# A change to a kernel

A Trainium2 kernel in raw Bass. Each change is traced through the code before it is run; then its result is given, and at the end why.

## The inputs

From the reference program:

~~~python
D_MODEL = 1024
BATCH = 1
SEQ = 128
DEPTH = 1
DEC_BATCH = 1
DEC_SEQ = 2048
PAST_LEN = 128
GRID_W = 64
D_MIX = D_MODEL
D_RNN = D_MIX // 2
D_HY = D_MIX - D_RNN
N_RNN_HEADS = 8
RNN_HEAD_DIM = D_RNN // N_RNN_HEADS
RG_CONV_W = 4
RG_C = 8.0
HY_CONV_W = 3
HY_ORDER = 2
HY_BANDS = 16
HY_EMB = 1 + 2 * HY_BANDS
HY_FH = 64
HY_DECAY_TARGET = 1e-2
HY_DECAY_PCT_SHORT = 0.3
HY_DECAY_PCT_LONG = 1.5
D_FF = ((8 * D_MODEL // 3 + 127) // 128) * 128
FFN_CONV_W = 3
D_IN = 2 * D_RNN + 3 * D_HY
N_MOD = 6
EPS = 1e-6
kernel_name = 'hymba_rglru_hyena_prefix_dit_step'
~~~

The reference program's inputs, by name, type and shape:

~~~text
x_prompt: float32 [1, 128, 1024]
x_sample: float32 [1, 2048, 1024]
state_rglru: float32 [1, 1, 2, 512]
c: float32 [1, 1024]
c_ctx: float32 [1024]
w_ada: float32 [1, 1024, 6144]
b_ada: float32 [1, 6144]
g_norm1: float32 [1, 1024]
g_norm2: float32 [1, 1024]
w_in: float32 [1, 1024, 2560]
rg_conv_w: float32 [1, 4, 512]
rg_conv_b: float32 [1, 512]
rg_gate_w: float32 [1, 2, 2, 8, 64, 64]
rg_gate_b: float32 [1, 2, 2, 512]
rg_a: float32 [1, 2, 512]
hy_conv_w: float32 [1, 3, 1536]
hy_conv_b: float32 [1, 1536]
hf_w1: float32 [1, 33, 64]
hf_b1: float32 [1, 64]
hf_w2: float32 [1, 64, 64]
hf_b2: float32 [1, 64]
hf_w3: float32 [1, 64, 2048]
hf_freq: float32 [1, 2, 64]
hy_bias: float32 [1, 2, 512]
g_rnn_out: float32 [1, 512]
g_hy_out: float32 [1, 512]
w_out: float32 [1, 1024, 1024]
w_up: float32 [1, 1024, 5632]
ffn_conv_w: float32 [1, 3, 3, 2816]
ffn_conv_b: float32 [1, 2816]
w_down: float32 [1, 2816, 1024]
g_final: float32 [1024]
~~~

## The kernel

This version passes the check below. Parts that the changes do not touch are left out, as marked.

~~~python
import math
from contextlib import ExitStack
import numpy as np
import concourse.bass as bass
from concourse import mybir
from concourse.alu_op_type import AluOpType as ALU
F32 = mybir.dt.float32
F32R = mybir.dt.float32r
ACT = mybir.ActivationFunctionType
P = 128
D_MODEL = 1024
KM = D_MODEL // P
SEQ_LAT, SEQ_CTX = 2048, 128
T = SEQ_LAT + SEQ_CTX
# ... lines 15 to 17 left out
CT = D_RNN // P
D_FF = 2816
KF = D_FF // P
HY_BANDS = 16
HY_EMB = 1 + 2 * HY_BANDS
HY_FH = 64
# ... lines 24 to 27 left out
N_IN = 5 * CT
# ... lines 29 to 32 left out
TT = T // P
POS_LAT, POS_CTX = 2 * SEQ_LAT, 2 * SEQ_CTX
POS = POS_LAT + POS_CTX
# ... lines 36 to 50 left out
LATE_PER_TURN = LATE_TILES // (2 * CT)
# ... lines 52 to 59 left out
    def __init__(self, engine, sem, start=0):
        self.engine, self.sem, self.start, self.n = engine, sem, start, 0
# ... lines 62 to 80 left out
def weight_split(nc, pool, wb, n, u, first=False, free=None):
# ... lines 82 to 92 left out
def in_proj(nc, sem, d, keep):
    with ExitStack() as ctx:
        def sb(name, shape, dt=F32):
            return ctx.enter_context(nc.sbuf_tensor(name, shape, dt))
# ... lines 97 to 110 left out
        with ExitStack() as lent:
            def borrowed(name, shape):
                return lent.enter_context(nc.sbuf_tensor(name, shape, F32))
# ... lines 114 to 148 left out
        gate_mm, gate_done, decay_done, root_done, gated, x_gated = (sem("rg_" + q) for q in (
            "gate_mm", "gate_done", "decay_done", "root_done", "gated", "x_gated"))
        weighed, input_ready, scanned, state_done, summed, out_ready = (sem("rg_" + q) for q in (
            "weighed", "input_ready", "scanned", "state_done", "summed", "out_ready"))
        params, ident, mod, act_c = (keep[q] for q in ("params", "ident", "mod", "act_c"))
# ... lines 154 to 170 left out
        flat = [(layer, b - lag * layer) for b in range(npos + lag) for layer in range(2) if 0 <= b - lag * layer < npos]
# ... lines 172 to 768 left out
                    unit(n)
# ... lines 770 to 821 stand in the diff
        wada, ada_rows = sb("wada_late", [P, 2, KM, P]), sb("ada_rows", [P, P])
        conv_bank = ctx.enter_context(nc.psum_tensor("conv_bank", [P, 4, 512], F32))
        filter_bank = ctx.enter_context(nc.psum_tensor("filter_bank", [P, 3, 512], F32))
        ctx_bank = ctx.enter_context(nc.psum_tensor("ctx_bank", [P, 512], F32)).rearrange("p (r c) -> p r c", r=2)
        ada_sums, ada_turned = ctx_bank[:, 1, 0:P], ctx_bank[:, 1, P:P + 2]
# ... lines 827 to 832 stand in the diff
        swap_ready, cross_ready, slots_ready = sem("swap_ready"), sem("cross_ready"), sem("slots_ready")
        re_ready, im_step = sem("filter_re_ready"), sem("filter_im_step")
        biased, ctx_step, ctx_biased, ctx_copied = (sem(q) for q in ("hy_biased", "ctx_step", "ctx_biased", "ctx_copied"))
# ... lines 836 to 850 stand in the diff
                def load_filter_inputs(ct):
                    sp.dma_start(decay[:], d["decay"][ct]).then_inc(decay_loaded, 16)
                    sp.dma_start(w3[:], d["mlp_w3"][ct]).then_inc(w3_loaded, 16)
                def load_ada(c):
                    if c >= 2:
# ... lines 856 to 864 stand in the diff
                    sp.dma_start(gates[:], d["pre"][ct + (1 + order) * CT]).then_inc(gates_loaded, 16)
                def wait_for_turn(turn):
                    sp.wait_ge(out["back2"], turn * 4 + 8)
# ... lines 868 to 900 stand in the diff
            @block.tensor
            def _(pe):
                def batch(stage, j, ct, order, turn, f_turn):
                    if (stage, j) in CONV_CHAIN:
                        at = CONV_CHAIN.index((stage, j))
                        bank = conv_bank[:, at % 4, :]
# ... lines 907 to 916 stand in the diff
                                pe.wait_ge(re_ready, f_turn * 9 + (jb + 2))
                        elif turn is not None:
                            pe.wait_ge(out[before], f_turn * 8 + (jb - 7))
                            if before == "f_second":
# ... lines 921 to 994 stand in the diff
                            pe.wait_ge(v_loaded, ct * 16 + 16)
                        else:
                            pe.wait_ge(out["ctx_back"], turn + 1)
                        pe.wait_ge(out["ctx_filter"], turn + 1)
                        last = pe.transpose(ctx_bank[:, 0, :P], (v, z)[order][:, CTX_AT:T], ident[:])
                    elif stage == "ctx_forward":
                        pe.wait_ge(out["ctx_turn"], turn + 1)
                        for part in range(2):
                            last = pe.matmul(ctx_bank[:, 0, P * part:P * part + P], ctx_fwd[:, 0, part], ctx_rows[:],
                                             start=True, stop=True)
                    elif stage == "ctx_back":
                        pe.wait_ge(out["ctx_forward"], turn + 1)
                        pe.wait_ge(out["ctx_taps"], turn + 1)
                        pe.wait_ge(out["ada_turn"], turn * LATE_PER_TURN + LATE_PER_TURN)
                        for part in range(2):
                            last = pe.matmul(ctx_bank[:, 1, :P], ctx_y[:, part], ctx_inv[:, part],
                                             start=(part == 0), stop=(part == 1))
                    elif stage == "ctx_taps":
                        if turn is not None:
                            pe.wait_ge(out["ctx_back"], turn + 1)
                        for half in range(2):
                            last = pe.matmul(ctx_bank[:, 1, P * half:P * half + P],
                                             hidden[:, POS_LAT + half * P:POS_LAT + half * P + P],
                                             w3[:, f_order(order, turn)], start=True, stop=True)
                    elif stage == "ctx_filter":
                        pe.wait_ge(out["ctx_taps"], f_turn + 1)
                        if turn is not None:
                            pe.wait_ge(ctx_biased, turn + 1)
                        else:
                            pe.wait_ge(tables_loaded, 16 * 4)
                        for part in range(2):
                            for half in range(2):
                                last = pe.matmul(ctx_bank[:, 0, P * part:P * part + P], ctx_fwd[:, half, part],
                                                 ctx_taps[:, half], start=(half == 0), stop=(half == 1))
                    elif stage == "ada":
                        pe.wait_ge(ada_loaded[j % 2], turn * 32 + (j // 2 * 16 + 16))
                        if j == 0:
                            pe.wait_ge(out["ctx_back"], turn + 1)
                            pe.wait_ge(out["ctx_taps"], taps_done(turn))
                        else:
                            pe.wait_ge(out["ada_turn"], turn * LATE_PER_TURN + j)
                        for k in range(KM):
                            group = k % 4
                            q = slice(COND_COLS * group, COND_COLS * group + COND_COLS)
                            last = pe.matmul(ada_sums[q], keep["act_c"][:, k], wada[:, j % 2, k],
                                             start=(k < 4), stop=(k >= 4))
# ... lines 1041 to 1046 stand in the diff
            def _(act):
                def batch(stage, j, ct, order, turn, f_turn):
                    at = CONV_CHAIN.index((stage, j)) if (stage, j) in CONV_CHAIN else 0
                    bank = conv_bank[:, at % 4, :]
# ... lines 1051 to 1070 stand in the diff
                            act.wait_ge(out["back2"], turn * 4 + 4)
                        if j >= 2:
                            act.wait_ge(slots_ready, turn * 8 + j - 1)
                        to = swapped[:, j % 2].rearrange("p q c -> p (q c)")
                        nc.scalar.activation(to[0:64], bank[64:128], ACT.Copy)
# ... lines 1076 to 1082 stand in the diff
                        to = f_re[:, 4 * j:4 * j + 4].rearrange("p q c -> p (q c)")
                        nc.scalar.activation(to[0:64], filtered[0:64], ACT.Copy)
                        last = nc.scalar.activation(to[64:128], filtered[0:64], ACT.Copy).then_inc(re_ready, 1)
                        if j == 0:
                            act.wait_ge(re_ready, f_turn * 9 + 1)
                            nc.scalar.activation(f_re[96:97, 0], filtered[96:97, 0:P], ACT.Copy).then_inc(re_ready, 1)
# ... lines 1089 to 1107 left out
            def _(pool):
                pool.sem_inc(out["back2"], 4)
                for name in finished:
                    pool.sem_clear(name)
                def batch(stage, j, ct, order, turn, f_turn):
                    if stage == "second":
                        if j == 0:
                            pool.wait_ge(out["f_second"], turn * 8 + 8)
                        pool.wait_ge(swap_ready, turn * 8 + j + 1)
                        nc.gpsimd.tensor_tensor(swapped[:, j % 2], swapped[:, j % 2], f_im[:, 4 * j:4 * j + 4],
                                                ALU.mult).then_inc(cross_ready, 1)
                    elif stage == "back2":
                        if j == 0:
                            pool.wait_ge(gates_loaded, turn * 16 + 16)
                        pool.wait_ge(biased, turn * 4 + j + 1)
                        at = slice(8 * j, 8 * j + 8)
                        view = lambda t: t.rearrange("p (m b) -> p m b", b=32)[:, :, at]
                        nc.gpsimd.tensor_tensor(view(z[:, :SEQ_LAT]), gated[:, j % 2].rearrange("p (m b) -> p m b", b=8),
                                                view(gates[:, :SEQ_LAT]), ALU.mult).then_inc(out[stage], 1)
                each_turn(pool, batch)
            @block.vector
            def _(dve):
                def batch(stage, j, ct, order, turn, f_turn):
                    at = CONV_CHAIN.index((stage, j)) if (stage, j) in CONV_CHAIN else 0
                    bank = conv_bank[:, at % 4, :]
# ... lines 1133 to 1150 stand in the diff
                        if j >= 2:
                            dve.wait_ge(out[stage], turn * 4 + j + 3)
                        nc.vector.scalar_tensor_tensor(
                            out=gated[:, j % 2].rearrange("p (m b) -> p m b", b=8),
# ... lines 1155 to 1172 stand in the diff
                        dve.wait_ge(mm[stage], f_turn * 8 + j + 1)
                        to = flat4(f_im[:, 4 * j:4 * j + 4])
# ... lines 1175 to 1209 left out
                    elif stage == "ada_turn":
                        dve.wait_ge(mm[stage], turn * LATE_PER_TURN + j + 1)
                        late = bass.ds(turn * LATE_PER_TURN + (ADA_EARLY // P + j), 1)
                        nc.vector.tensor_scalar(keep["mod"][:, late, :], ada_turned.unsqueeze(1),
# ... lines 1214 to 1220 stand in the diff
                gain = params[:, g0:g0 + KM].unsqueeze(2).broadcast_to([P, KM, 2])
                nc.vector.scalar_tensor_tensor(out=keep["scale2"][:], in0=keep["mod"][:, SCALE2:SCALE2 + KM, :],
                                               scalar=1.0, in1=gain, op0=ALU.add, op1=ALU.mult)
def taps_done(turn):
    return 2 * CT if isinstance(turn, int) and turn == 2 * CT - 1 else turn + 2
def f_order(order, turn):
    return 0 if turn is None else 1 - order
def f_ct(order, turn, ct):
    return 0 if turn is None else ct + order
# ... lines 1230 to 1235 left out
        last = pe.matmul(bank[:, n * P:n * P + P], column(n).broadcast_to([P, P]), ident[:], start=True, stop=True)
    return last
def out_and_up(nc, sem, d, keep, finished):
    pitch = GRID_W + 2
    with ExitStack() as ctx:
        def sb(name, shape, dt=F32):
            return ctx.enter_context(nc.sbuf_tensor(name, shape, dt))
# ... lines 1243 to 1248 left out
        xn = sb("normed", [P, 4, KM, P])
        columns_o, columns_x = sb("out_columns", [P, 2, 2]), sb("up_columns", [P, 1])
        banks = ctx.enter_context(nc.psum_tensor("out_up_banks", [P, 8, 512], F32))
        wb = weight_buffers(sb, sem, keep["zero"], "up")
        with ExitStack() as lent:
            def borrowed(name, shape, dt=F32):
                return lent.enter_context(nc.sbuf_tensor(name, shape, dt))
# ... lines 1256 to 1267 left out
        flat = h[:, :2 * row].rearrange("p (s n) -> p s n", n=row)
# ... lines 1269 to 1277 left out
        r_out, h_out, gated, added = (sem("out_" + q) for q in ("r_scaled", "h_added", "gated", "x_added"))
# ... lines 1279 to 1289 left out
        params, mod, ident, ones = (keep[q] for q in ("params", "mod", "ident", "ones"))
        shift, scale = mod[:, SHIFT2:SHIFT2 + KM, :], keep["scale2"]
        go0, fw0, fb0 = PARAMS["go"][0], PARAMS["ffn_w"][0], PARAMS["ffn_b"][0]
        taps = [(dy, dx) for dy in range(3) for dx in range(3)]
        def which(t):
# ... lines 1295 to 1302 left out
        def normed(t):
# ... lines 1304 to 1747 left out
def ffn_down(nc, sem, d, keep):
    with ExitStack() as ctx:
        def sb(name, shape, dt=F32):
            return ctx.enter_context(nc.sbuf_tensor(name, shape, dt))
# ... lines 1752 to 1756 left out
        gated = sb("down_gated", [P, 512])
        gate, gain = sb("down_gate", [P, D_MODEL]), sb("down_gain", [P, D_MODEL])
        column = sb("down_column", [P, 1])
        banks = ctx.enter_context(nc.psum_tensor("down_banks", [P, 8, 512], F32))
# ... lines 1761 to 1769 left out
        params, mod, ident = keep["params"], keep["mod"], keep["ident"]
# ... lines 1771 to 1790 left out
        with nc.Block() as block:
            @block.sync
            def _(sp):
# ... lines 1794 to 1807 left out
                def store(i):
# ... lines 1809 to 1830 left out
            def _(pe):
# ... lines 1832 to 1834 left out
                for n, (g, k) in enumerate(steps):
# ... lines 1836 to 1838 left out
                    for at, i in enumerate(DOWN_GROUPS[g]):
                        slot = i % 4
# ... lines 1841 to 1898 left out
            def _(dve):
# ... lines 1900 to 1946 left out
                        rstd(DOWN_GROUPS[g - 1][0] + k - 3)
# ... lines 1948 to 1963 stand in the diff
    back1 = np.zeros((32, 2, 64, 2, 64))
# ... lines 1965 to 1973 left out
    back1[0, 0, 32, 0], back1[0, 1, 32, 0] = 1, (-1.0) ** b
# ... lines 1975 to 1982 stand in the diff
        re = 2 * np.cos(2 * np.pi * a * k / 64) if k else np.ones(32)
# ... lines 1984 to 1990 stand in the diff
    w = unit_root(np.outer(n, k), 256)
    re, im = w.real.copy(), w.imag.copy()
# ... lines 1993 to 1998 left out
def filter_tables():
# ... lines 2000 to 2002 left out
    feats, decay = np.zeros((HY_EMB, POS), f32), np.zeros((CT, P, ROW_TILES, P), f32)
# ... lines 2004 to 2011 stand in the diff
        t = pos / f32(length - 1)
# ... lines 2013 to 2019 left out
def build(nc, d):
    with ExitStack() as ctx:
        def stage_semaphores():
            names, life = [], ExitStack()
            def sem(name):
                names.append(life.enter_context(nc.semaphore(name)))
                return names[-1]
            return sem, names, life
        keep = {name: ctx.enter_context(nc.sbuf_tensor(name, shape, F32)) for name, shape in (
# ... lines 2029 to 2032 left out
        keep["filled"] = ctx.enter_context(nc.semaphore("filled"))
        home_life = ExitStack()
        for name, shape in (("home", [P, 2 * POS]), ("w3", [P, 2, P]), ("f_first_t", [P, P])):
            keep[name] = home_life.enter_context(nc.sbuf_tensor(name, shape, F32))
        keep["hidden"], keep["decay"] = keep["home"][:, :POS], by_position(keep["home"][:, POS:])
        sem, first_names, first_life = stage_semaphores()
        in_proj(nc, sem, d, keep)
        sem, second_names, second_life = stage_semaphores()
# ... lines 2041 to 2043 left out
        sem, third_names, third_life = stage_semaphores()
        out_and_up(nc, sem, d, keep, second_names)
        second_life.close()
        sem, fourth_names, fourth_life = stage_semaphores()
# ... lines 2048 to 2055 left out
def units(w, order=None):
# ... lines 2057 to 2059 left out
def layout(x_prompt, x_sample, state_rglru, c, c_ctx, w_ada, b_ada, g_norm1, g_norm2, w_in, rg_conv_w, rg_conv_b,
# ... lines 2061 to 2076 left out
    first, filter_first, second, back1, back2 = latent_tables()
    ctx_forward, ctx_back = context_tables()
    feats, decay = filter_tables()
    up = units(w_up[0])
    arrays = {
# ... lines 2082 to 2094 left out
        "first_table": first.astype(f32), "filter_first_table": filter_first.astype(f32), "second_table": second.astype(f32), "back1_table": back1.astype(f32),
        "back2_table": back2.astype(f32), "ctx_forward_table": ctx_forward.astype(f32),
# ... lines 2097 to 2103 stand in the diff
    from concourse.bass_utils import run_bass_kernel_spmd
    nc = bacc.Bacc("TRN2", target_bir_lowering=False, num_devices=1, dynamic_dma_scratch_size=4096)
# ... lines 2106 to 2116 left out
~~~

## The check

Each version is built for the chip and then run in the instruction-level simulator with its race detector on. The run must end, and the outputs must be finite and agree with the reference within bounds. A version can fail by a data race, a semaphore race, a deadlock, NaN or inf, wrong values, a read of memory that it has not written, or a refusal by the build. The simulator fills memory that was never written with NaN and refuses most reads of bytes that still belong to an earlier tile.

## Change 1, to the kernel above

~~~diff
--- before.py
+++ after.py
@@ -770,52 +770,67 @@
 def interleave(*lists):
     keyed = [((i + 0.5) / len(x), n, i) for n, x in enumerate(lists) for i in range(len(x))]
     return [lists[n][i] for _, n, i in sorted(keyed)]
-CONV_FORWARD = ([("turn_rows", j) for j in range(4)] + [("first", j) for j in range(8)]
-                + [("turn_back", j) for j in range(8)] + [("second", j) for j in range(8)])
-CONV_BACK = ([("back1", j) for j in range(8)] + [("turn_pairs", j) for j in range(8)]
-             + [("back2", j) for j in range(4)])
+def moved(stages, *names):
+    out = []
+    for stage, j in stages:
+        out.append((stage, j))
+        if stage in names:
+            out.append((stage + "_send", j))
+            if j >= 2:
+                out.append((stage + "_fetch", j - 2))
+            if j == 7:
+                out += [(stage + "_fetch", 6), (stage + "_fetch", 7)]
+    return out
 def one_ahead(producer, consumer):
     return [(producer, 0)] + [x for j in range(8) for x in ((producer, j + 1), (consumer, j)) if x[1] < 8]
-FILTER_FIRST, FILTER_SECOND = one_ahead("taps", "f_first"), one_ahead("f_turn_back", "f_second")
-CTX_FORWARD = [("ctx_turn", 0), ("ctx_forward", 0)]
-CTX_BACK = [("ctx_back", 0)]
-CTX_TAPS, CTX_FILTER = [("ctx_taps", 0)], [("ctx_filter", 0)]
-ADA = [(stage, j) for j in range(LATE_PER_TURN) for stage in ("ada", "ada_turn")]
-BATCHES = {"turn_rows": 4, "first": 8, "turn_back": 8, "second": 8, "back1": 8, "turn_pairs": 8, "back2": 4,
-           "taps": 8, "f_first": 8, "f_turn_back": 8, "f_second": 8,
+def numbered(stage, *which):
+    return [(stage, j) for j in which]
+CONV_FIRST = (numbered("turn_rows", 0, 1) + numbered("first", 0, 1) + numbered("turn_rows", 2) + numbered("first", 2, 3)
+              + numbered("turn_rows", 3) + numbered("first", 4, 5, 6, 7))
+CONV_MIDDLE = (numbered("second", 0, 1, 2, 3) + [x for j in range(4) for x in (("back1", j), ("second", j + 4))]
+               + numbered("back1", 4, 5, 6, 7))
+CONV_LAST = numbered("back2", 0, 1, 2, 3)
+FILTER_FIRST, FILTER_SECOND = one_ahead("taps", "f_first"), numbered("f_second", *range(8))
+CONV_CHAIN = CONV_FIRST + CONV_MIDDLE + CONV_LAST
+FILTER_CHAIN = FILTER_FIRST + FILTER_SECOND
+BATCHES = {"turn_rows": 4, "first": 8, "second": 8, "back1": 8, "back2": 4, "taps": 8, "f_first": 8, "f_second": 8,
            "ctx_turn": 1, "ctx_forward": 1, "ctx_back": 1, "ctx_taps": 1, "ctx_filter": 1,
            "ada": LATE_PER_TURN, "ada_turn": LATE_PER_TURN}
-ONLY_FILTER = FILTER_FIRST[:8] + CTX_TAPS + FILTER_FIRST[8:] + FILTER_SECOND + CTX_FILTER
-ONLY_CONV = interleave(CONV_FORWARD, CTX_FORWARD) + interleave(CONV_BACK, ADA + CTX_BACK)
-def merge(pattern, conv, filter_, ctx):
-    conv_left, filter_left = iter(conv), iter(filter_)
-    merged = [next(conv_left if x == "c" else filter_left) for x in pattern]
-    assert len(merged) == len(conv) + len(filter_)
-    return interleave(merged, ctx)
-BOTH = (merge("ccfcccffccfccfccfcfccfccfccfcfccfccfccfcfccf", CONV_FORWARD, FILTER_FIRST,
-              [CTX_FORWARD[0], CTX_TAPS[0], CTX_FORWARD[1]])
-        + merge("ccfcfcfcfccfcfccffccccffcccffccffcff", CONV_BACK, FILTER_SECOND, ADA + [CTX_BACK[0], CTX_FILTER[0]]))
-CONV_CHAIN = CONV_FORWARD + CONV_BACK
-FILTER_CHAIN = FILTER_FIRST + FILTER_SECOND
+def ada(j):
+    return [("ada", j), ("ada_turn", j), ("ada_load", j)]
+SEND_FIRST = moved(CONV_FIRST, "first")
+SEND_BACK_ONLY = interleave(moved(CONV_MIDDLE, "back1"), [("bulk", 0)])
+SEND_FILTER = interleave(moved(FILTER_FIRST, "f_first"), [("ctx_turn", 0), ("ctx_taps", 0), ("ctx_forward", 0)] + ada(0))
+SEND_BACK = interleave(moved(CONV_MIDDLE, "back1"), [("bulk", 0)] + ada(1))
+FILTER_ONCE = interleave(moved(FILTER_FIRST, "f_first"), [("ctx_taps", 0)])
+BOTH = ([("store", 0)] + SEND_FILTER + SEND_BACK
+        + interleave(FILTER_SECOND[:6], ada(2) + ada(3) + [("ctx_back", 0)]) + CONV_LAST
+        + interleave(FILTER_SECOND[6:], [("ctx_filter", 0)]))
+ONLY_CONV = (ada(0)[:2] + [("ctx_turn", 0)] + ada(0)[2:] + [("ctx_forward", 0)] + ada(1) + SEND_BACK_ONLY
+             + ada(2) + ada(3) + [("ctx_back", 0)] + CONV_LAST)
+SLOT_ROWS = [j % 2 * 4 + j // 2 for j in range(8)]
+def across(rows):
+    return rows.rearrange("(k s) i c -> (s i) k c", s=4)
 def hyena(nc, sem, d, keep, finished):
     with ExitStack() as ctx:
         def sb(name, shape, dt=F32):
             return ctx.enter_context(nc.sbuf_tensor(name, shape, dt))
         hidden, decay, w3, f_first_t = (keep[q] for q in ("hidden", "decay", "w3", "f_first_t"))
-        first_t, second_t = sb("first_table", [P, 256]), sb("second_table", [P, 32, P])
+        first_t, second_t = sb("first_table", [P, 2, P]), sb("second_table", [P, 32, P])
         back1_t, back2_t = sb("back1_table", [P, 32, P]), sb("back2_table", [P, 64])
         ctx_fwd, ctx_inv = sb("ctx_forward_table", [P, 2, 2, P]), sb("ctx_back_table", [P, 2, P])
         v = sb("hy_v", [P, T])
         z = sb("hy_z", [P, T])
         gates = sb("hy_gates", [P, T])
         rows = sb("hy_rows", [P, 16, P])
-        spectrum_c = sb("hy_by_channel", [P, 64, 64])
-        spectrum_p = sb("hy_by_slot", [P, 32, P])
-        swapped = sb("hy_swapped", [P, 2, 4, P])
-        gated = swapped[:].rearrange("p j q c -> p j (q c)")
-        taps = sb("taps", [P, 2, 4, P])
-        f_by_channel = sb("f_by_channel", [P, 64, 64])
-        f_by_slot = sb("f_by_slot", [P, 2, 4, P])
+        sent = sb("hy_sent", [P, 4, 4, P])
+        spectrum = sb("hy_spectrum", [P, 32, P])
+        pairs = sb("hy_pairs", [P, 32, P])
+        swapped = rows[:, 8:].rearrange("p (j q) c -> p j q c", q=4)
+        gated = swapped.rearrange("p j q c -> p j (q c)")
+        taps = rows[:, :8].rearrange("p (j q) c -> p j q c", q=4)
+        f_sent = sb("f_sent", [P, 4, 4, P])
+        f_spectrum = sb("f_spectrum", [P, 32, P])
         f_re, f_im = sb("filter_re", [P, 32, P]), sb("filter_im", [P, 32, P])
         ctx_rows, ctx_y, ctx_tmp = sb("ctx_rows", [P, P]), sb("ctx_y", [P, 2, P]), sb("ctx_tmp", [P, 2, P])
         ctx_taps, ctx_f = sb("ctx_taps", [P, 2, P]), sb("ctx_f", [P, 3, P])
@@ -827,6 +842,11 @@
         ada_loaded = [sem("late_ada_loaded0"), sem("late_ada_loaded1")]
         mm = {q: sem(f"{q}_mm") for q in BATCHES}
         out = {q: sem(f"{q}_out") for q in BATCHES}
+        sent_done = [sem(f"hy_sent{i}_done") for i in range(4)]
+        f_sent_done = [sem(f"f_sent{i}_done") for i in range(4)]
+        spectrum_loaded, pairs_loaded, f_spectrum_loaded = (sem(q) for q in (
+            "hy_spectrum_loaded", "hy_pairs_loaded", "f_spectrum_loaded"))
+        first_loaded = sem("first_table_loaded")
         second_loaded, tables_loaded = sem("second_table_loaded"), sem("hy_tables_loaded")
         v_loaded, gates_loaded, z_stored = sem("hy_v_loaded"), sem("hy_gates_loaded"), sem("hy_z_stored")
         decay_loaded, w3_loaded = sem("decay_loaded"), sem("w3_loaded")
@@ -836,15 +856,18 @@
         params, ident = keep["params"], keep["ident"]
         hb0 = PARAMS["hy_b"][0]
         def each_turn(engine, batch, both=True):
-            for stage, j in ONLY_FILTER:
+            for stage, j in FILTER_ONCE:
                 batch(stage, j, 0, 0, None, 0)
-            for ct in range(CT - 1):
-                for order in range(2):
-                    for stage, j in BOTH:
-                        batch(stage, j, ct, order, ct * 2 + order, ct * 2 + (order + 1))
-            for order in range(2):
-                for stage, j in (BOTH, ONLY_CONV)[order]:
-                    batch(stage, j, CT - 1, order, 2 * (CT - 1) + order, 2 * (CT - 1) + order + 1)
+            for stage, j in SEND_FIRST:
+                batch(stage, j, 0, 0, 0, 1)
+            for stage, j in FILTER_SECOND + [("ctx_filter", 0)]:
+                batch(stage, j, 0, 0, None, 0)
+            for turn in range(2 * CT):
+                ct, order = divmod(turn, 2)
+                for stage, j in (SEND_FIRST if turn else []) + (BOTH if turn < 2 * CT - 1 else ONLY_CONV):
+                    batch(stage, j, ct, order, turn, turn + 1)
+        def sends_before(stage, j, turn, f_turn):
+            return f_turn * 2 + j // 4 if stage == "f_first" else turn * 4 + (2 if stage == "back1" else 0) + j // 4
         with nc.Block() as block:
             @block.sync
             def _(sp):
@@ -856,9 +879,6 @@
                         sp.wait_ge(mm["ada"], c - 1)
                     if c < LATE_TILES:
                         sp.dma_start(wada[:, c % 2], d["w_ada_late"][c]).then_inc(ada_loaded[c % 2], 16)
-                def load_ada_of(turn):
-                    for j in range(LATE_PER_TURN):
-                        load_ada(LATE_PER_TURN * turn + 2 + j)
                 def load_v(ct):
                     sp.dma_start(v[:], d["pre"][ct]).then_inc(v_loaded, 16)
                 def load_gates(ct, order):
@@ -868,33 +888,54 @@
                     sp.wait_ge(out["ctx_back"], turn + 2)
                 def store_z(ct):
                     sp.dma_start(d["mixed"][ct + CT], z[:]).then_inc(z_stored, 16)
-                sp.sem_inc(w3_loaded, 16)
+                def batch(stage, j, ct, order, turn, f_turn):
+                    if stage in ("first_send", "back1_send"):
+                        stage = stage[:-5]
+                        sp.wait_ge(out[stage], turn * 8 + j + 1)
+                        sp.dma_start(d["swap_" + stage][j], sent[:, j % 4]).then_inc(sent_done[j % 4], 16)
+                    elif stage == "f_first_send":
+                        sp.wait_ge(out["f_first"], f_turn * 8 + j + 1)
+                        sp.dma_start(d["swap_f_first"][j], f_sent[:, j % 4]).then_inc(f_sent_done[j % 4], 16)
+                    elif stage == "first_fetch":
+                        sp.wait_ge(sent_done[j % 4], sends_before("first", j, turn, f_turn) * 16 + 16)
+                        sp.dma_start(spectrum[SLOT_ROWS[j]:P:8], across(d["swap_first"][j])).then_inc(spectrum_loaded, 16)
+                    elif stage == "back1_fetch":
+                        sp.wait_ge(sent_done[j % 4], sends_before("back1", j, turn, f_turn) * 16 + 16)
+                        sp.dma_start(pairs[SLOT_ROWS[j]:P:8], across(d["swap_back1"][j])).then_inc(pairs_loaded, 16)
+                    elif stage == "f_first_fetch":
+                        sp.wait_ge(f_sent_done[j % 4], sends_before("f_first", j, turn, f_turn) * 16 + 16)
+                        sp.dma_start(f_spectrum[SLOT_ROWS[j]:P:8],
+                                     across(d["swap_f_first"][j])).then_inc(f_spectrum_loaded, 16)
+                    elif stage == "store":
+                        if order == 0 and ct:
+                            wait_for_turn(turn - 1)
+                            store_z(ct - 1)
+                    elif stage == "bulk":
+                        if order == 1:
+                            wait_for_turn(turn - 1)
+                            load_gates(ct, 1)
+                            if ct + 1 < CT:
+                                load_v(ct + 1)
+                        else:
+                            if ct:
+                                sp.wait_ge(z_stored, ct * 16)
+                                load_gates(ct, 0)
+                            if ct + 1 < CT:
+                                sp.wait_ge(out["taps"], ct * 16 + 16)
+                                sp.wait_ge(out["ctx_taps"], ct * 2 + 2)
+                                load_filter_inputs(ct + 1)
+                    elif stage == "ada_load":
+                        load_ada(LATE_PER_TURN * turn + 2 + j)
+                sp.dma_start(first_t[:], d["first_table"]).then_inc(first_loaded, 16)
+                load_v(0)
                 sp.dma_start(second_t[:], d["second_table"]).then_inc(second_loaded, 16)
-                sp.dma_start(first_t[:], d["first_table"]).then_inc(second_loaded, 16)
                 for dst, src in ((ctx_fwd, "ctx_forward_table"), (ctx_inv, "ctx_back_table"),
                                  (back1_t, "back1_table"), (back2_t, "back2_table")):
                     sp.dma_start(dst[:], d[src]).then_inc(tables_loaded, 16)
-                load_v(0)
                 load_gates(0, 0)
                 load_ada(0)
                 load_ada(1)
-                for ct in range(CT - 1):
-                    sp.wait_ge(out["taps"], ct * 16 + 16)
-                    sp.wait_ge(out["ctx_taps"], ct * 2 + 2)
-                    load_filter_inputs(ct + 1)
-                    load_ada_of(ct * 2)
-                    wait_for_turn(ct * 2)
-                    load_gates(ct, 1)
-                    load_v(ct + 1)
-                    load_ada_of(ct * 2 + 1)
-                    wait_for_turn(ct * 2 + 1)
-                    store_z(ct)
-                    sp.wait_ge(z_stored, ct * 16 + 16)
-                    load_gates(ct + 1, 0)
-                load_ada_of(2 * CT - 2)
-                wait_for_turn(2 * CT - 2)
-                load_gates(CT - 1, 1)
-                load_ada_of(2 * CT - 1)
+                each_turn(sp, batch)
                 wait_for_turn(2 * CT - 1)
                 store_z(CT - 1)
                 sp.wait_ge(z_stored, 16 * CT)
@@ -907,10 +948,12 @@
                         if at >= 4:
                             before, jb = CONV_CHAIN[at - 4]
                             pe.wait_ge(out[before], turn * BATCHES[before] + jb + 1)
+                        elif turn:
+                            pe.wait_ge(biased, turn * 4 - 3 + at)
                     elif (stage, j) in FILTER_CHAIN:
                         at = FILTER_CHAIN.index((stage, j))
                         bank = filter_bank[:, at % 3]
-                        before, jb = FILTER_CHAIN[at - 3 if at >= 3 else (30, 31, 29)[at]]
+                        before, jb = FILTER_CHAIN[at - 3 if at >= 3 else 21 + at]
                         if at >= 3:
                             pe.wait_ge(out[before], f_turn * 8 + (jb + 1))
                             if before == "f_second":
@@ -921,74 +964,55 @@
                                 pe.wait_ge(re_ready, f_turn * 9 + (jb - 7))
                     four = lambda t: t.rearrange("p (q c) -> p q c", q=4)
                     if stage == "turn_rows":
-                        if j == 0:
-                            if order == 0:
-                                pe.wait_ge(v_loaded, ct * 16 + 16)
-                            else:
-                                pe.wait_ge(out["back2"], turn * 4 + 4)
+                        if order == 0:
+                            pe.wait_ge(v_loaded, ct * 16 + 16)
+                        else:
+                            pe.wait_ge(out["back2"], turn * 4 + j // 2 + 3)
                         for q in range(4):
                             last = pe.transpose(four(bank)[:, q], (v, z)[order][:, 4 * j + q:SEQ_LAT:16], ident[:])
                     elif stage == "first":
                         pe.wait_ge(out["turn_rows"], turn * 4 + j // 2 + 1)
                         if j == 0:
-                            pe.wait_ge(second_loaded, 32)
-                        for q in range(2):
-                            last = pe.matmul(bank[:, 256 * q:256 * q + 256], rows[:, 2 * j + q], first_t[:],
-                                             start=True, stop=True)
-                    elif stage == "turn_back":
+                            pe.wait_ge(first_loaded, 16)
+                        last = pe.matmul(bank, first_t[:, j % 2], rows[:, j // 2 * 4:j // 2 * 4 + 4]
+                                         .rearrange("p s c -> p (s c)"), start=True, stop=True)
+                    elif stage == "second":
                         if j == 0:
-                            pe.wait_ge(out["first"], turn * 8 + 8)
+                            pe.wait_ge(spectrum_loaded, turn * 128 + 128)
                         for q in range(4):
                             g = 4 * j + q
-                            last = pe.transpose(four(bank)[:, q], spectrum_c[:, 2 * g:2 * g + 2, :]
-                                                .rearrange("p r b -> p (r b)"), ident[:])
-                    elif stage == "second":
-                        pe.wait_ge(out["turn_back"], turn * 8 + j + 1)
+                            last = pe.matmul(four(bank)[:, q], second_t[:, g], spectrum[:, g], start=True, stop=True)
+                    elif stage == "back1":
+                        pe.wait_ge(slots_ready, turn * 8 + j + 1)
+                        if turn == 0 and j == 0:
+                            pe.wait_ge(tables_loaded, 16 * 4)
                         for q in range(4):
                             g = 4 * j + q
-                            last = pe.matmul(four(bank)[:, q], second_t[:, g], spectrum_p[:, g], start=True, stop=True)
-                    elif stage == "back1":
-                        pe.wait_ge(slots_ready, turn * 8 + j + 1)
-                        for q in range(4):
-                            g = 4 * j + q
-                            last = pe.matmul(four(bank)[:, q], spectrum_p[:, g], back1_t[:, g], start=True, stop=True)
-                    elif stage == "turn_pairs":
+                            last = pe.matmul(four(bank)[:, q], back1_t[:, g], spectrum[:, g], start=True, stop=True)
+                    elif stage == "back2":
                         if j == 0:
-                            pe.wait_ge(out["back1"], turn * 8 + 8)
-                        flat = spectrum_c[:].rearrange("p r b -> p (r b)")
-                        for q in range(4):
-                            g = 4 * j + q
-                            last = pe.transpose(four(bank)[:, q], flat[:, g:4096:32], ident[:])
-                    elif stage == "back2":
-                        pe.wait_ge(out["turn_pairs"], turn * 8 + 2 * j + 2)
+                            pe.wait_ge(pairs_loaded, turn * 128 + 128)
                         for q in range(8):
-                            last = pe.matmul(bank[:, 64 * q:64 * q + 64], spectrum_p[:, 8 * j + q], back2_t[:],
+                            last = pe.matmul(bank[:, 64 * q:64 * q + 64], pairs[:, 8 * j + q], back2_t[:],
                                              start=True, stop=True)
                     elif stage == "taps":
-                        if j == 0:
-                            pe.wait_ge(w3_loaded, f_ct(order, turn, ct) * 16 + 16)
+                        if j == 0 and f_ct(order, turn, ct):
+                            pe.wait_ge(w3_loaded, f_ct(order, turn, ct) * 16)
                         for q in range(4):
                             rt = 4 * j + q
                             last = pe.matmul(four(bank)[:, q], hidden[:, rt * P:rt * P + P],
                                              w3[:, f_order(order, turn)], start=True, stop=True)
                     elif stage == "f_first":
                         pe.wait_ge(out["taps"], f_turn * 8 + j + 1)
+                        last = pe.matmul(bank, f_first_t[:], taps[:, j % 2].rearrange("p q c -> p (q c)"),
+                                         start=True, stop=True)
+                    elif stage == "f_second":
+                        if j == 0:
+                            pe.wait_ge(f_spectrum_loaded, f_turn * 128 + 128)
+                        if turn is None and j == 0:
+                            pe.wait_ge(second_loaded, 16)
                         for q in range(4):
-                            last = pe.matmul(four(bank)[:, q], taps[:, j % 2, q], f_first_t[:],
-                                             start=True, stop=True)
-                    elif stage == "f_turn_back":
-                        if j == 0:
-                            pe.wait_ge(out["f_first"], f_turn * 8 + 8)
-                        for q in range(4):
-                            g = 4 * j + q
-                            last = pe.transpose(four(bank)[:, q], f_by_channel[:, 2 * g:2 * g + 2, :]
-                                                .rearrange("p r b -> p (r b)"), ident[:])
-                    elif stage == "f_second":
-                        pe.wait_ge(out["f_turn_back"], f_turn * 8 + j + 1)
-                        if turn is None and j == 0:
-                            pe.wait_ge(second_loaded, 32)
-                        for q in range(4):
-                            last = pe.matmul(four(bank)[:, q], second_t[:, 4 * j + q], f_by_slot[:, j % 2, q],
+                            last = pe.matmul(four(bank)[:, q], second_t[:, 4 * j + q], f_spectrum[:, 4 * j + q],
                                              start=True, stop=True)
                     elif stage == "ctx_turn":
                         if order == 0:
@@ -1041,6 +1065,8 @@
                     elif stage == "ada_turn":
                         pe.wait_ge(out["ada"], turn * LATE_PER_TURN + j + 1)
                         last = pe.matmul(ada_turned, ada_rows[:], keep["pick"][:], start=True, stop=True)
+                    else:
+                        return
                     last.then_inc(mm[stage], 1)
                 each_turn(pe, batch)
             @block.scalar
@@ -1051,20 +1077,22 @@
                     filtered = filter_bank[:, FILTER_CHAIN.index((stage, j)) % 3] if (stage, j) in FILTER_CHAIN else None
                     if stage == "turn_rows":
                         act.wait_ge(mm[stage], turn * 4 + j + 1)
+                        if j == 2:
+                            act.wait_ge(out["back2"], turn * 4 + 4)
                         nc.scalar.activation(rows[:, 4 * j:4 * j + 4].rearrange("p q c -> p (q c)"), bank,
                                              ACT.Copy).then_inc(out[stage], 1)
                     elif stage == "first":
                         act.wait_ge(mm[stage], turn * 8 + j + 1)
-                        for q in range(2):
-                            last = nc.scalar.activation(spectrum_c[:, :, 8 * j + 4 * q:8 * j + 4 * q + 4],
-                                                        bank[:, 256 * q:256 * q + 256].rearrange("p (r b) -> p r b", b=4),
-                                                        ACT.Copy)
-                        last.then_inc(out[stage], 1)
+                        if sends_before(stage, j, turn, f_turn):
+                            act.wait_ge(sent_done[j % 4], sends_before(stage, j, turn, f_turn) * 16)
+                        nc.scalar.activation(sent[:, j % 4].rearrange("p q c -> p (q c)"), bank,
+                                             ACT.Copy).then_inc(out[stage], 1)
                     elif stage == "f_first":
                         act.wait_ge(mm[stage], f_turn * 8 + j + 1)
-                        nc.scalar.activation(
-                            f_by_channel[:, :, 8 * j:8 * j + 8].rearrange("p r (q b) -> p r q b", b=2),
-                            filtered.rearrange("p (q r b) -> p r q b", q=4, b=2), ACT.Copy).then_inc(out[stage], 1)
+                        if sends_before(stage, j, turn, f_turn):
+                            act.wait_ge(f_sent_done[j % 4], sends_before(stage, j, turn, f_turn) * 16)
+                        nc.scalar.activation(f_sent[:, j % 4].rearrange("p q c -> p (q c)"), filtered,
+                                             ACT.Copy).then_inc(out[stage], 1)
                     elif stage == "second":
                         act.wait_ge(mm[stage], turn * 8 + j + 1)
                         if j == 0:
@@ -1076,7 +1104,8 @@
                         nc.scalar.activation(to[64:128], bank[0:64], ACT.Copy).then_inc(swap_ready, 1)
                     elif stage == "back1":
                         act.wait_ge(mm[stage], turn * 8 + j + 1)
-                        nc.scalar.activation(spectrum_c[:, 8 * j:8 * j + 8, :].rearrange("p r b -> p (r b)"), bank,
+                        act.wait_ge(sent_done[j % 4], sends_before(stage, j, turn, f_turn) * 16)
+                        nc.scalar.activation(sent[:, j % 4].rearrange("p q c -> p (q c)"), bank,
                                              ACT.Copy).then_inc(out[stage], 1)
                     elif stage == "f_second":
                         act.wait_ge(mm[stage], f_turn * 8 + j + 1)
@@ -1133,18 +1162,15 @@
                     filtered = filter_bank[:, FILTER_CHAIN.index((stage, j)) % 3] if (stage, j) in FILTER_CHAIN else None
                     bias = params[:, bass.ds(ct + (hb0 + order * CT), 1)]
                     flat4 = lambda t: t.rearrange("p q c -> p (q c)")
-                    if stage in ("turn_back", "turn_pairs"):
-                        dve.wait_ge(mm[stage], turn * 8 + j + 1)
-                        nc.vector.tensor_copy(flat4(spectrum_p[:, 4 * j:4 * j + 4]), bank).then_inc(out[stage], 1)
-                    elif stage == "second":
+                    if stage == "second":
                         if j == 0:
                             dve.wait_ge(re_ready, turn * 9 + 9)
                         dve.wait_ge(swap_ready, turn * 8 + j + 1)
-                        nc.vector.tensor_tensor(flat4(spectrum_p[:, 4 * j:4 * j + 4]), bank, flat4(f_re[:, 4 * j:4 * j + 4]),
+                        nc.vector.tensor_tensor(flat4(spectrum[:, 4 * j:4 * j + 4]), bank, flat4(f_re[:, 4 * j:4 * j + 4]),
                                                 ALU.mult).then_inc(out[stage], 1)
                         dve.wait_ge(out[stage], turn * 8 + j + 1)
                         dve.wait_ge(cross_ready, turn * 8 + j + 1)
-                        nc.vector.tensor_tensor(spectrum_p[:, 4 * j:4 * j + 4], spectrum_p[:, 4 * j:4 * j + 4],
+                        nc.vector.tensor_tensor(spectrum[:, 4 * j:4 * j + 4], spectrum[:, 4 * j:4 * j + 4],
                                                 swapped[:, j % 2], ALU.add).then_inc(slots_ready, 1)
                     elif stage == "back2":
                         dve.wait_ge(mm[stage], turn * 4 + j + 1)
@@ -1155,18 +1181,13 @@
                             in0=(v, z)[order][:, :SEQ_LAT].rearrange("p (m b) -> p m b", b=32)[:, :, 8 * j:8 * j + 8], scalar=bias,
                             in1=bank.rearrange("p (b m) -> p m b", b=8), op0=ALU.mult, op1=ALU.add).then_inc(biased, 1)
                     elif stage == "taps":
-                        if turn is not None and j == 0:
-                            dve.wait_ge(decay_loaded, f_ct(order, turn, ct) * 16 + 16)
+                        if j == 0 and f_ct(order, turn, ct):
+                            dve.wait_ge(decay_loaded, f_ct(order, turn, ct) * 16)
                         dve.wait_ge(mm[stage], f_turn * 8 + j + 1)
                         if j >= 2:
                             dve.wait_ge(mm["f_first"], f_turn * 8 + j - 1)
                         nc.vector.tensor_tensor(flat4(taps[:, j % 2]), filtered, flat4(decay[:, 4 * j:4 * j + 4]),
                                                 ALU.mult).then_inc(out[stage], 1)
-                    elif stage == "f_turn_back":
-                        dve.wait_ge(mm[stage], f_turn * 8 + j + 1)
-                        if j >= 2:
-                            dve.wait_ge(mm["f_second"], f_turn * 8 + j - 1)
-                        nc.vector.tensor_copy(flat4(f_by_slot[:, j % 2]), filtered).then_inc(out[stage], 1)
                     elif stage == "f_second":
                         if j == 0:
                             dve.wait_ge(re_ready, f_turn * 9 + 2)
@@ -1214,7 +1235,6 @@
                                                 params[:, bass.ds(turn * LATE_PER_TURN + (PARAMS["ada_b"][0] + ADA_EARLY // P + j), 1)],
                                                 None, ALU.add).then_inc(out[stage], 1)
                 dve.sem_inc(out["ctx_back"], 1)
-                dve.sem_inc(decay_loaded, 16)
                 each_turn(dve, batch)
                 dve.wait_ge(out["ada_turn"], LATE_TILES)
                 g0 = PARAMS["g2"][0]
@@ -1948,16 +1968,21 @@
                 for i in DOWN_GROUPS[-1]:
                     evict(i)
                     rstd(i)
+def row_places(p):
+    j = np.argsort(SLOT_ROWS)[p % 8]
+    return j, p // 32, p // 8 % 4
+def slot_b(j, q, i):
+    return 16 * (2 * (j % 2) + q) + 4 * (j // 2) + i
 def unit_root(x, n):
     return np.exp(-2j * np.pi * (x % n) / n)
 def latent_tables():
     b = np.arange(64)
-    first, filter_first = np.zeros((32, 4, 32, 2, 4)), np.zeros((64, 2, 32, 2, 2))
+    first, filter_first = np.zeros((32, 4, 2, 32, 2, 2)), np.zeros((64, 2, 32, 2, 2))
     for k in range(32):
         re = unit_root(b * k, 64).real
         im = unit_root(b * k, 64).imag if k else unit_root(b * 32, 64).real
         for q in range(4):
-            first[:, q, k, 0, q], first[:, q, k, 1, q] = re[:32], im[:32]
+            first[:, q, q // 2, k, 0, q % 2], first[:, q, q // 2, k, 1, q % 2] = re[:32], im[:32]
         for q in range(2):
             filter_first[:, q, k, 0, q], filter_first[:, q, k, 1, q] = re, im
     second = np.zeros((32, 2, 64, 2, 64))
@@ -1975,8 +2000,10 @@
     w = unit_root(np.outer(b, np.arange(1, 32)), 64)
     second[0, 0, :, 0, 33:], second[0, 0, :, 1, 33:] = w.real, w.imag
     back1[0, 0, 33:, 0], back1[0, 1, 33:, 0] = 2 * w.real.T, 2 * w.imag.T
-    r = np.arange(64)
-    second = second[:, :, r // 4 + 16 * (r % 4)]
+    j, s, i = row_places(np.arange(P))
+    second = second[:, s // 2, slot_b(j, s % 2, i)]
+    at = np.arange(P)
+    back1 = back1[:, :, :, at // 2 % 2, 32 * (at % 2) + at // 4]
     back2 = np.zeros((32, 2, 2, 32, 2))
     a = np.arange(32)
     for k in range(32):
@@ -1984,7 +2011,8 @@
         im = -2 * np.sin(2 * np.pi * a * k / 64) if k else (-1.0) ** a
         for half in range(2):
             back2[k, 0, half, :, half], back2[k, 1, half, :, half] = re / 4096, im / 4096
-    return (first.reshape(P, 256), filter_first.reshape(P, P), second.reshape(32, P, P).transpose(1, 0, 2),
+    back2 = back2.reshape(32, 4, 64)[4 * j + i, s]
+    return (first.reshape(P, 2, P), filter_first.reshape(P, P), second.reshape(32, P, P).transpose(1, 0, 2),
             back1.reshape(32, P, P).transpose(1, 0, 2), back2.reshape(P, 64))
 def context_tables():
     n, k = np.arange(256), np.arange(128)
@@ -2004,8 +2032,7 @@
     m = np.arange(P)
     for rt in range(ROW_TILES):
         if rt < 32:
-            slot = 2 * rt + m % 2
-            length, n = SEQ_LAT, 64 * (m // 2) + slot // 4 + 16 * (slot % 4)
+            length, n = SEQ_LAT, 64 * (m // 2) + slot_b(rt // 4, m % 2, rt % 4)
         else:
             length, n = SEQ_CTX, 128 * (rt - 32) + m
         pos = np.where(n < length, n, 2 * length - n).astype(f32)
@@ -2097,7 +2124,7 @@
         "ctx_back_table": ctx_back.astype(f32),
     }
     return {name: np.ascontiguousarray(a) for name, a in arrays.items()}
-SCRATCH = {"pre": [N_IN - CT, P, T], "mixed": [KM, P, T], "x1": [TT, P, D_MODEL], "normed": [TT, P, KM, P], "hidden_ff": [KF, P, T], "hidden": [HY_FH, POS]}
+SCRATCH = {"swap_first": [8, P, 4, P], "swap_back1": [8, P, 4, P], "swap_f_first": [8, P, 4, P], "pre": [N_IN - CT, P, T], "mixed": [KM, P, T], "x1": [TT, P, D_MODEL], "normed": [TT, P, KM, P], "hidden_ff": [KF, P, T], "hidden": [HY_FH, POS]}
 OUTPUTS = {"y": [TT, P, D_MODEL], "states": [P, CT, 2]}
 def kernel(**inputs):
     import concourse.bacc as bacc
~~~

### Trace

1. Hunks in order.
- Schedules: `turn_back`, `turn_pairs` and `f_turn_back` go. `moved` adds `_send` and `_fetch` stages. CONV_CHAIN has 32 entries, FILTER_CHAIN 24.
- SBUF: new `sent`, `spectrum`, `pairs`, `f_sent`, `f_spectrum`. `swapped`/`gated` become `rows[:, 8:]`, `taps` becomes `rows[:, :8]`.
- Semaphores: `sent_done[4]`, `f_sent_done[4]`, three `*_loaded` for fetches, `first_loaded`.
- `each_turn` is reordered; `sends_before` is added.
- SP: `load_ada_of` removed; a `batch` with sends, fetches, store, bulk, ada_load; the pre-increment of `w3_loaded` removed.
- PE: bank wait on `biased`; filter index `21 + at`; new operands; `else: return`.
- ACT: evictions into `sent`/`f_sent`; a `back2` wait at `turn_rows` 2.
- DVE: copies removed, `spectrum` renamed, `decay_loaded` counts lowered.
- Host tables re-permuted; three DRAM scratch tensors.

2. Space, per partition. Removed: 16+16+4+4+16+4 = 60 KiB. Added: 8+16+16+8+16 = 64 KiB. The total cannot be formed from the printed lines. Twelve semaphores are added, six removed.

3. Send slots. Each slot gets four sends a turn (first j, j+4, back1 j, j+4), so `turn*4 + 2 + j//4` counts correctly. Turn 1, back1 j=5: ACT needs `sent_done[1] >= 7*16`, the fetch needs 8*16. One DMA is in flight per slot, since ACT rewrites a slot only after the previous send. Fetch semaphores are waited at `turn*128 + 128`, all eight. `SLOT_ROWS[j]:P:8` gives 16 partitions, and j=0..7 cover all 128. `across` gives [16, 32, 128], matching. Whether the builder accepts a partition step of 8 on a DMA, the Trainium skill does not say.

4. Is `spectrum` overwritten while back1 of the previous turn reads it? first_fetch needs the send, which needs `out["first"]` of this turn, which follows `mm["first"]`. The Trainium skill (TensorE: Matmul & The Clock Gate) states that matmuls complete in program order, so back1 of the previous turn is done. DVE writes were awaited by PE through `slots_ready`. The same chain covers `pairs` (back2, then back1 next turn) and `f_spectrum`. DRAM `swap_first[j]`: the earlier fetch was awaited by PE at `spectrum_loaded` before this turn's `first`. Closed.

5. `taps` as `rows[:, :8]`. DVE writes `taps[:, 0]` after `mm["taps"]`, and PE issues taps after all eight `first` matmuls of the turn, so their reads are over. In the other direction, ACT `turn_rows` 0 writes rows 0..3 after `mm["turn_rows"]`, which follows the earlier f_first matmuls on PE; those waited `out["taps"]`. Ordered, including the prologue.

6. `swapped` as `rows[:, 8:]`. `out["back2"]` starts at 4 and reaches 4t+8 after turn t. ACT `turn_rows` 2 waits `turn*4 + 4`, so Pool has finished reading `gated`; j=3 follows on ACT. ACT `second` writes after `mm["second"]`, later than `first` 4..7. DVE `gated` write follows its own final add on `swapped`, and `mm["back2"]` follows back1 7, which waited `slots_ready`. Closed.

7. Banks. At 28..31 (back2) use banks 0..3. Next turn at=0 waits `biased >= 4t-3`: turn 1 gives 1, back2 j=0, bank 0. at=3 gives 4. In CONV_MIDDLE at 12..15 are second 0..3; at 16 (back1 0) waits `out["second"] >= 1`, which follows `swap_ready`. at 17 (second 4) waits second 1; at 20 (back1 2) waits back1 0. FILTER_CHAIN 21..23 are f_second 5..7 on banks 0..2; `f_turn*8 + jb - 7` with f_turn=1, jb=5 gives 6, correct, and `re_ready` 9-2 = 7 is j=5 with the extra increment. at 16 (f_second 0) waits entry 13: the order is taps0, taps1, f0, taps2, f1, ..., so entry 13 is taps 7; the generic wait covers it.

8. Reads of `z` in `turn_rows`, order 1. PE waits `out["back2"] >= turn*4 + j//2 + 3`. For turn 1, Pool's turn-0 batch jb brings the count to 5+jb. j=0 waits 7, so jb 0..2 are done. Pool batch jb writes columns with c mod 32 in 8jb..8jb+7. `turn_rows` j reads c ≡ 4j+q mod 16: j=0 reads residues 0..3 and 16..19, batches 0 and 2; j=1 reads 4..7 and 20..23, the same, waits 7. j=2, 3 read batches 1 and 3, wait 8. Exact, element by element. The ranges interleave with the unfinished batch 3 without sharing an element.

9. `z`, `v`, `gates` by DMA. `store` in turn 2 calls `wait_for_turn(1)`; `bulk` then waits `z_stored >= 16` before `load_gates`, and Pool writes `z` only after `gates_loaded >= turn*16+16`. Gates loads: prologue, then one per turn 1..7, so counts match. `load_v(ct+1)` in the order-1 bulk follows `wait_for_turn(turn-1)`, covering DVE reads of `v` and the ctx stages of that turn. `load_filter_inputs(ct+1)` in turn 2ct waits `out["taps"] >= 16ct+16`: f_turn 0..2ct+1 give 8(2ct+2), equal. Turn 2ct+1 taps wait `w3_loaded >= (ct+1)*16`; three loads give 48. `ctx_taps` comes after taps 0 on PE, so it inherits that wait.

10. Does `f_re` get overwritten before `second` reads it? In BOTH, f_second of f_turn t+1 follows SEND_BACK; its matmul follows back1 7, which waited `slots_ready`, covering DVE and Pool reads. Prologue f_second supplies turn 0. Turn 0 `second` lacks a `second_loaded` wait, but prologue f_second waited for it earlier on PE. `ctx_filter` and back1 wait `tables_loaded`.

11. Deadlock among SP waits? SP blocks on `mm["ada"] >= c-1` at ada_load j, placed after ada j in the common order. ada 0 waits `out["ctx_taps"] >= turn+2`; in SEND_FILTER ctx_taps precedes `ada(0)`. It waits `out["ctx_back"] >= turn+1` from the previous turn. All engines walk one list, and each wait found points to an earlier entry: sends follow their stage, fetch 6, 7 precede `second` 0 and back2. `bulk` falls mid SEND_BACK, before back2 needs gates. In ONLY_CONV `taps_done(7)` = 8 equals the eight ctx_taps.

12. ctx bank sharing. ada writes `ctx_bank[:, 1]` while ctx_forward results in `ctx_bank[:, 0]` are read; both halves are one bank. In BOTH, ada 0 now directly follows ctx_forward in the ctx list, and its printed waits are `ada_loaded`, `ctx_back` of the previous turn and `ctx_taps` only. Before the change ada 0 sat in the back half behind many conv stages. The Trainium skill (PSUM — Partial Sum Buffer) states that different columns of one bank and quadrant still collide across engines. The DVE ctx evictions are in left-out lines. If DVE evicts ctx_forward, DVE `taps` or `second` stages later on DVE could order it; positions decide. Keys: ctx_forward at 2.5/6 = 0.417, ada 0 at 0.583. `moved(FILTER_FIRST)` has 32 entries; indices 13..18 lie between. The list runs t0,t1,f0,s0,t2,f1,s1,t3,f2,s2,g0,t4,f3,s3,g1,t5,f4,s4,g2: indices 13..18 are s3,g1,t5,f4,s4,g2. f4 waits only on taps 4 (index 11), before ctx_forward; t5 waits on f2's eviction. Nothing orders ada 0 behind the ctx_forward eviction, and no printed wait names `out["ctx_forward"]` before ctx_back.

13. ONLY_CONV is tighter. PE runs ada 0, ada_turn 0, then ctx_turn writes the bank with waits only on `out["ctx_back"]` and `out["ctx_filter"]`, while DVE reads `ada_turned` after `mm["ada_turn"]`. Then ctx_forward is followed at once by ada 1, which waits `ada_loaded` and `out["ada_turn"]` only, while the ctx_forward result is read. In BOTH, ctx_back likewise precedes no wait for ctx_filter beyond `ctx_biased`. These are disjoint columns of one bank; the earlier code also let ctx_taps write half 1 beside ctx_turn's eviction in half 0, so a detector working by address has tolerated that pattern, and one working by bank would have needed those distances.

14. Weighing. Steps 3 to 11 close. Steps 12 and 13 show same-bank, disjoint-column overlaps without a printed wait; the passing version has ctx_taps waiting only on `ctx_back` after ctx_turn, the same kind, which lowers their weight. The tables were not verified numerically, and the strided-partition fetch is the riskiest new access, closed by `sent_done` and the 128-count waits. A pass is forecast, with the bank conflict next.

Verdict before the run: it passes the check (chance of passing: 57 in 100).

### Result

The version failed with a data race.

~~~text
PsumBankConflict: PSUM bank conflict (core 0): PE WRITE(ctx_bank) and the earlier Activation READ(ctx_bank) both use PSUM bank 7, partitions 0-31, and nothing orders them: the earlier instruction is Activation instruction #358 and engine PE is only synchronized with Activation instructions through #357.
Prior Instruction I-8722 : ACT Activation wait:S[ctx_turn_mm]>=1 out=[dt.float32@ctx_rows_set:[[128, 128], [1, 128]]] in=[dt.float32@ctx_bank_set:[[512, 128], [1, 128]], 0, 1, 0] func=ActivationFunctionType.Copy  update:S[ctx_turn_out]++1
Current Instruction I-5974 :  PE Matmult wait:S[ctx_back_out]>=1 out=[dt.float32@ctx_bank_set+256:[[512, 128], [1, 128]]] in=[dt.float32@w3_set+128:[[256, 128], [1, 128]], dt.float32@home_set+4096:[[8704, 128], [1, 128]]] start_tensor_calc=True stop_tensor_calc=True tile_size=(128, 128) tile_position=(0, 0) 
~~~

## Trying a fix

PE writes `ctx_bank_set+256`, the `ctx_taps` half, while Activation instruction #358 may still read the `ctx_turn` result in the other half of bank 7. The Matmult waits only for `ctx_back_out` >= 1; PE knows Activation through #357. The new `SEND_FILTER` puts only `taps` 2, `f_first` 1 and `taps` 3 on PE between the two, and their bank waits reach no Activation read later than that of `f_first` 0, which precedes #358. The old merge held many more stages there. The same slip sits at `ctx_forward` after `ctx_taps`, at `ada` 0 after `ctx_forward`, and in `ONLY_CONV`, where `ctx_turn` follows `ada_turn` 0 and `ada` 1 follows `ctx_forward`. Each needs the previous stage's `out` count on PE; reordering `ONLY_CONV` lets one set of waits serve both schedules.

~~~diff
--- before.py
+++ after.py
@@ -807,5 +807,5 @@
         + interleave(FILTER_SECOND[:6], ada(2) + ada(3) + [("ctx_back", 0)]) + CONV_LAST
         + interleave(FILTER_SECOND[6:], [("ctx_filter", 0)]))
-ONLY_CONV = (ada(0)[:2] + [("ctx_turn", 0)] + ada(0)[2:] + [("ctx_forward", 0)] + ada(1) + SEND_BACK_ONLY
+ONLY_CONV = ([("ctx_turn", 0), ("ctx_forward", 0)] + ada(0) + ada(1) + SEND_BACK_ONLY
              + ada(2) + ada(3) + [("ctx_back", 0)] + CONV_LAST)
 SLOT_ROWS = [j % 2 * 4 + j // 2 for j in range(8)]
@@ -1024,4 +1024,5 @@
                     elif stage == "ctx_forward":
                         pe.wait_ge(out["ctx_turn"], turn + 1)
+                        pe.wait_ge(out["ctx_taps"], taps_done(turn))
                         for part in range(2):
                             last = pe.matmul(ctx_bank[:, 0, P * part:P * part + P], ctx_fwd[:, 0, part], ctx_rows[:],
@@ -1037,4 +1038,5 @@
                         if turn is not None:
                             pe.wait_ge(out["ctx_back"], turn + 1)
+                            pe.wait_ge(out["ctx_turn"], turn + 1)
                         for half in range(2):
                             last = pe.matmul(ctx_bank[:, 1, P * half:P * half + P],
@@ -1056,4 +1058,5 @@
                             pe.wait_ge(out["ctx_back"], turn + 1)
                             pe.wait_ge(out["ctx_taps"], taps_done(turn))
+                            pe.wait_ge(out["ctx_forward"], turn + 1)
                         else:
                             pe.wait_ge(out["ada_turn"], turn * LATE_PER_TURN + j)
~~~

Each matmul into `ctx_bank` now follows the reads of the stage before it. The counts fit: `ctx_turn` and `ctx_forward` give one per turn, and `taps_done` gives `turn + 2`, or 8 in turn 7. Every wait names an earlier entry of the common list, so no deadlock is expected. The risks are left-out evictions whose `out` count likely, but not certainly, covers all bank reads, a hidden fault in the strided fetches, and the tables. Chance of passing: 73 in 100.

The patched version passed the check.

The pass bears out that the `out["ctx_turn"]` wait cures the reported conflict; the patched version was not run on a chip. The waits before `ctx_forward` and `ada` 0 and the reordering of `ONLY_CONV` were not tested alone, and rest on left-out evictions, as the forecast says. The early `ada` 0 and `ada_turn` 0 in the last turn are given up; an overlap of one stage's bank reads with the next stage's matmuls is what the rule forbids.

## Why change 1 failed

The Trainium skill (PSUM — Partial Sum Buffer) states the rule: two engines may not use one bank and quadrant at once, even on disjoint columns. On a chip an overlap in time raises a collision error and can corrupt the read (not run). Before the change, `turn_back` 0 stood between the pair and waited `out["first"] >= turn * 8 + 8`, which counts ACT copies later than that of `ctx_turn`.

The trace in hindsight. Steps 12 and 13 found the rule and the bank; steps 13 and 14 then discounted them. Step 13 said "the earlier code also let ctx_taps write half 1 beside ctx_turn's eviction in half 0, so a detector working by address has tolerated that pattern", and step 14 lowered the weight on that ground. It assumed that the pair was unordered before. Expanding the old `merge` pattern shows `turn_back` 0 and other ordering stages between them, which the change removed or re-interleaved.

Step 12 counted positions for `ctx_forward` and `ada` 0, but the trace never did so for `ctx_turn` and `ctx_taps`, which entries 3 to 7 of `moved(FILTER_FIRST, "f_first")` separate. It also spoke of "The DVE ctx evictions"; the message shows the `ctx_turn` eviction on ACT.

The further suspicions, `ada` 0 after `ctx_forward`, and in `ONLY_CONV` `ctx_turn` after `ada_turn` 0 and `ada` 1 after `ctx_forward`, are all removed in the patched version; whether any of them fails alone was not run. Step 13 also set `ctx_filter` after `ctx_back` beside them as a gap. The patch leaves that pair as it was and the check passed, so the `ctx_biased` wait did not need another beside it; the line that reads the `ctx_back` result is left out.

To carry over. When a change removes or re-interleaves stages, take each pair of uses of one PSUM bank and quadrant by two different engines, disjoint columns included, and find what orders the earlier access before the later one. If the old code had no direct wait, find the wait of another stage that ordered them and check that it, or another that does the same, still lies between the two.
